# A change to a kernel

A Trainium2 kernel in raw Bass. Each change is traced through the code before it is run; then its result is given, and at the end why.

## The inputs

From the reference program:

~~~python
D_MODEL = 1024
BATCH = 1
SEQ = 256
DEPTH = 2
GRID_W = 64
CTX_LEN = 256
HEAD_DIM = 64
A_HEADS = 8
A_KV_HEADS = 2
A_WINDOW = 128
A_BLOCK = 128
B_HEADS = 8
NA_ROWS = 8
NA_COLS = 16
QA_W = A_HEADS * HEAD_DIM
KVA_W = A_KV_HEADS * HEAD_DIM
QKVB_W = B_HEADS * HEAD_DIM
EVEN_SPLITS = (QA_W, QA_W + KVA_W, QA_W + 2 * KVA_W, QA_W + 2 * KVA_W + QKVB_W, QA_W + 2 * KVA_W + 2 * QKVB_W)
EVEN_IN = QA_W + 2 * KVA_W + 3 * QKVB_W
EVEN_OUT = (A_HEADS + B_HEADS) * HEAD_DIM
C_HEADS = 16
C_Q_RANK = 384
C_KV_RANK = 256
C_NOPE = 64
C_ROPE = 32
C_V = 64
C_IN = C_Q_RANK + C_KV_RANK + C_ROPE
C_OUT = C_HEADS * C_V
Q_BLOCK = 128
D_FF = 4 * D_MODEL
N_EVEN = (DEPTH + 1) // 2
N_ODD = DEPTH // 2
ROPE_THETA = 10000.0
NORM_EPS = 1e-6
NEG_INF = -1e30
DEPTH_2 = 1
EPS = 1e-6
DN_HEADS = 4
DN_DK = 128
DN_DV = 128
DN_KEY = DN_HEADS * DN_DK
DN_VAL = DN_HEADS * DN_DV
DN_CONV = 3
CHUNK = 64
SC_WIDTH = 512
SC_CONV = 3
FN_GROUPS = 4
FN_GROUP_DIM = 128
N_BRANCH = 3
def setup_inputs(seed=0):
    out = dict(first_inputs(seed))
    for name, value in second_inputs(seed + 1).items():
        if name != "x":
            out[name + "_2"] = value
    return out
def setup_inputs(seed=0):
    import zlib
    import numpy as np
    out = dict(_drawn_inputs(seed))
    spreads = {}
    factors = {'norm_mix': 6.616,
     'a_q_norm': 8.0,
     'a_k_norm': 8.0,
     'a_sink': 8.0,
     'b_q_norm': 8.0,
     'b_k_norm': 8.0,
     'b_rpb': 8.0,
     'o_qa_norm': 8.0,
     'o_kva_norm': 6.375,
     'o_qn_nope': 8.0,
     'o_qn_rope': 8.0,
     'o_kn_nope': 8.0,
     'o_kn_rope': 8.0,
     'ctx_2': 52.552,
     'c_ctx_2': 64.0,
     'b_mod_2': 4.518,
     'norm1_g_2': 8.0,
     'dn_a_log_2': 3.57,
     'dn_dt_bias_2': 2.796,
     'dn_onorm_g_2': 200.0,
     'b_gate_2': 22.071,
     'norm2_g_2': 64.0,
     'final_g_2': 28.005,
     'w_fn_out_2': 5.574}
    for name, (base, spread) in spreads.items():
        noise = np.random.default_rng([zlib.crc32(name.encode()), seed]).standard_normal(out[name].shape)
        drawn = base * np.exp(spread * noise) if base else spread * noise
        out[name] = jnp.asarray(drawn.astype(out[name].dtype))
    for name, factor in factors.items():
        out[name] = (out[name] * factor).astype(out[name].dtype)
    return out
~~~

## The kernel

This version passes the check below. Parts that the changes do not touch are left out, as marked.

~~~python
from contextlib import ExitStack
import numpy as np
import concourse.bass as bass
from concourse import mybir
F32 = mybir.dt.float32
F32R = mybir.dt.float32r
ALU = mybir.AluOpType
ACT = mybir.ActivationFunctionType
AX = mybir.AxisListType
P = 128
D = 1024
DC = D // P
# ... lines 13 to 17 left out
GRID = 64
# ... lines 19 to 25 left out
DN_HEADS = 4
# ... lines 27 to 29 left out
LEVELS = [1, 2, 4, 8, 16, 32, 64]
PART = 8
PARTS = 4
MAIN_BANKS = 6
# ... lines 34 to 46 left out
SHARED, N_SHARED = columns([("ident", P), ("ones", P), ("eps", 1)])
# ... lines 48 to 68 left out
def const_arrays():
# ... lines 70 to 82 left out
    first = np.clip(q % GRID - 8, 0, GRID - 16)
# ... lines 84 to 112 left out
WEIGHTS = {
# ... lines 114 to 123 left out
def build(nc, dram, out):
    with ExitStack() as ctx:
# ... lines 126 to 128 left out
        def sem(name):
            if name not in sems:
                sems[name] = ctx.enter_context(nc.semaphore(name))
            return sems[name]
# ... lines 133 to 151 left out
        ident = shared[:, SHARED["ident"]]
        ones = shared[:, SHARED["ones"]]
# ... lines 154 to 161 left out
        def k2(name):
            return consts[:, C2[name]]
# ... lines 164 to 177 left out
        qk = take(13, TOK)
        v0 = take(4, 640)
        near = take(8, 2 * LAT)
        prob = [take(TOK) for _ in range(4)]
        probT = [take(TOK) for _ in range(3)]
# ... lines 183 to 190 left out
        prob1 = [take(TOK) for _ in range(4)]
        probT1 = [take(TOK) for _ in range(3)]
        rtmp1 = take(2, LAT)
        placed = [0]
        def split_tensor(name, *shape, at=None):
            n = int(np.prod(shape))
            if at is None:
# ... lines 198 to 211 left out
        for name, chunks, width in (("mlp0", 8, TOK), ("mlp1", 16, LAT), ("ffn", FF2 // P, LAT)):
            first = placed[0] + (0 if name == "ffn" else 3 * TOK)
            HID[name] = [split_tensor(f"{name}_hidden_{part}", chunks, width, at=first + n * chunks * width)
# ... lines 215 to 221 left out
        kT = take(DN_HEADS, TOK)
        qT = take(DN_HEADS, LAT)
        vT = take(DN_HEADS, TOK)
        Y = vT
# ... lines 226 to 228 left out
        conv = early[:, 2048:3584].rearrange("p (a b) -> p a b", b=512)
        Amat = early[:, 0:2048].rearrange("p (a b) -> p a b", b=512)
        attnT = early[:, 2048:4096].rearrange("p (a b) -> p a b", b=512)
        ktok = take(4, 512)
        vtok = [h[:, 2 * t:2 * t + 2, LAT:TOK] for t in range(4)]
        otok = scb.rearrange("p a b -> p (a b)").rearrange("p (a b) -> p a b", b=512)
        decay = take(8)
        beta, gl, G, tG, eG, eGL, eKD, nG, nbeG = (take(4, 8) for _ in range(9))
        dtmp = take(3, 4, 8)
# ... lines 238 to 249 stand in the diff
        take(3, 4 * LAT)
        gates = take(24, LAT)
        onT = take(4, LAT)
        merged = take(8, LAT)
        psum_filled = [sem(f"psum_filled{b}") for b in range(8)]
        psum_drained = [sem(f"psum_drained{b}") for b in range(8)]
        groups = {}
        opened = [0]
        stream = []
        parts = []
        weights_in = [sem(f"weights_in{r}") for r in range(RING)]
        def filled(eng, tag):
            b, n = groups[tag]
            eng.wait_ge(psum_filled[b], n + 1)
        def drained(eng, tag):
            b, n = groups[tag]
            eng.wait_ge(psum_drained[b], n + 1)
        def bank(tag):
            return banks[groups[tag][0]]
        def free(tag):
            return psum_drained[groups[tag][0]]
        def even_units():
            units = []
            for c in range(8):
                for hf in range(2):
                    rows = slice(hf * HD, hf * HD + HD)
                    for t in range(4):
                        a = c < 4
# ... lines 278 to 286 left out
                        units.append(dict(
                            q=qk[rows, c, t * P:(t + 1) * P], k=qk[rows, kc, lo:TOK], n=TOK - lo, bias=bias,
# ... lines 289 to 308 left out
        def even_items():
            return [dict(tag=("even", i), rows=slice(0, P), w=TOK, mat=k0("pair"), scale=1.0,
                         outs=[(slice(0, P), par("gain_even")[:, i:i + 1], qk[:, i, :])]) for i in range(13)]
# ... lines 312 to 323 left out
        ROPE = {
            "even": ([qk[:, c, 0:LAT] for c in (0, 1, 2, 3, 12)], slice(0, P), k0("rot"), k0("cos"), k0("sin"), rtmp,
# ... lines 326 to 334 left out
        block = ctx.enter_context(nc.Block())
        @block.tensor
        def _(pe):
            mm = nc.tensor.matmul
            def open_group(tag, which=None):
                if which is None:
                    g = opened[0]
                    opened[0] += 1
                    b, n = g % MAIN_BANKS, g // MAIN_BANKS
                else:
                    b = MAIN_BANKS + which % 2
                    n = sum(1 for t in groups.values() if t[0] == b)
                groups[tag] = (b, n)
                if n:
                    pe.wait_ge(psum_drained[b], n)
                return banks[b]
            def close(ins, tag):
                ins.then_inc(psum_filled[groups[tag][0]], 1)
            def take_block(name, blk):
                n = len(stream)
                stream.append([name, blk, None])
                pe.wait_ge(weights_in[n % RING], 16 * (n // RING + 1))
                rows, cols, _ = WEIGHTS[name]
                kc = rows // P
                return ring[n % RING][:, 0:kc * cols].rearrange("p (k c) -> p k c", c=cols)
            def release_block(tag):
                stream[-1][2] = tag
            def product(tag, kc, lhsT, rhs, rows=slice(0, P), width=TOK, before=None):
                b = open_group(tag)
                for k in range(kc):
                    if before:
                        before(k)
                    last = mm(b[rows, 0:width], lhsT(k), rhs(k), start=k == 0, stop=k == kc - 1)
                close(last, tag)
# ... lines 369 to 379 left out
            def split_linear(name, blocks, hi, lo, width, tag, before=None):
                rows, cols, _ = WEIGHTS[name]
                kc = rows // P
                m = 0
                for blk in blocks:
                    stream.append([name, blk, None])
                    for mi in range(cols // P):
                        t = tag(m)
                        b = open_group(t)
                        for k0 in range(0, kc, PART):
# ... lines 390 to 394 left out
                            for k in range(k0, k0 + n):
# ... lines 396 to 398 left out
                                mm(b[:, 0:width], wh, hi(k), start=k == 0, stop=False)
                                mm(b[:, 0:width], wh, lo(k), start=False, stop=False)
                                last = mm(b[:, 0:width], wl, hi(k), start=False, stop=k == kc - 1)
# ... lines 402 to 406 left out
                        close(last, t)
# ... lines 408 to 411 left out
            def ada_turn():
# ... lines 413 to 415 left out
                b = open_group(("adaT", n, blk))
                for mi in range(4):
                    ins = nc.tensor.transpose(b[:, 2 * mi:2 * mi + 2], ada_row[0:2, 0, mi * P:(mi + 1) * P],
                                              ident[0:2, 0:2])
                close(ins, ("adaT", n, blk))
            def ada_step():
# ... lines 422 to 427 left out
                b = open_group(("ada", n, blk))
                for k in range(DC):
                    last = mm(b[0:2, :], cond[:, n // 2, k, :], w[:, k, :], start=k == 0, stop=k == DC - 1)
                close(last, ("ada", n, blk))
                release_block(("ada", n, blk))
            def norm(name, width):
                t = (name, "ss")
                b = open_group(t)
                for c in range(DC):
                    pe.wait_ge(sem(f"{name}_sq"), c + 1)
                    ins = mm(b[:, 0:width], ones, sq[:, c % 2, 0:width], start=c == 0, stop=c == DC - 1)
                    if c < DC - 1:
                        ins.then_inc(sem(f"{name}_used"), 1)
                close(ins, t)
            def mean_of(name, i):
# ... lines 443 to 445 left out
                b = open_group(t)
                close(mm(b[it["rows"], 0:it["w"]], it["mat"], sq[it["rows"], i % 2, 0:it["w"]],
                         start=True, stop=True), t)
            def rope(name, i):
                acts, rows, swap, _, _, _, src = ROPE[name]
                pe.wait_ge(sem(f"{name}_scaled"), src[i][1] + 1)
                t = (name, "rot", i)
                b = open_group(t)
                close(mm(b[rows, 0:LAT], swap, acts[i], start=True, stop=True), t)
            def attention(name):
# ... lines 456 to 458 left out
                for i in range(n + lag + 1):
                    if i < n:
                        u = units[i]
                        t = (name, "s", i)
                        b = open_group(t)
                        ins = mm(b[:, 0:u["n"]], u["q"], u["k"], start=True, stop=u["bias"] is None)
                        if u["bias"] is not None:
                            ins = mm(b[:, 0:LAT], ident, u["bias"], start=False, stop=True)
                        close(ins, t)
                    if lag <= i < n + lag:
# ... lines 469 to 472 left out
                        b = open_group(t)
                        for kt in range(u["n"] // P):
                            ins = nc.tensor.transpose(b[:, kt * P:(kt + 1) * P],
                                                      a["prob"][j % 4][:, kt * P:(kt + 1) * P], ident)
# ... lines 477 to 559 left out
            for name, n, width in (("cq", 3, LAT), ("ckv", 2, TOK)):
                t = (name, "ss")
                b = open_group(t)
                for i in range(n):
                    pe.wait_ge(sem(f"{name}_sq"), i + 1)
                    ins = mm(b[:, 0:width], ones, sq[:, i % 2, 0:width], start=i == 0, stop=i == n - 1)
                    if i < n - 1:
                        ins.then_inc(sem(f"{name}_used"), 1)
                close(ins, t)
# ... lines 569 to 632 left out
            for i in range(8):
                pe.wait_ge(sem("l2_sq"), i + 1)
                width = TOK if i < 4 else LAT
                product(("l2", i), 1, lambda k: ones, lambda k: sq[:, i % 2, 0:width], width=width)
            pe.wait_ge(sem("g_ready"), 1)
            for t in range(4):
                b = open_group(("G", t))
                mm(b[:, 0:4], k2("until0"), gl[:, t, 0:4], start=True, stop=True)
                mm(b[:, 4:8], k2("until1"), gl[:, t, 4:8], start=True, stop=True)
                close(mm(b[:, 8:16], ones, gl[:, t, :], start=True, stop=True), ("G", t))
            for g in range(4):
                product(("f1", g), 2, lambda k: fu[:, k, g * P:(g + 1) * P],
                        lambda k: k2("dft_tok")[:, k * 512:(k + 1) * 512],
                        before=(lambda k: drained(pe, ("fu", k))) if g == 0 else None)
            for g in range(4):
                drained(pe, ("f1", g))
                b = open_group(("f2", g))
                mm(b[:, 0:LAT], k2("dft_cos"), fAS[:, g % 2, 0:LAT], start=True, stop=False)
                close(mm(b[:, 0:LAT], k2("dft_nsin"), fAS[:, g % 2, LAT:], start=False, stop=True), ("f2", g))
            for name, src, ready in (("kt", kT, "k_unit"), ("vt", vT, "v_silu")):
                for t in range(4):
                    pe.wait_ge(sem(ready), 4)
                    b = open_group((name, t))
                    for hd in range(DN_HEADS):
# ... lines 657 to 664 stand in the diff
            def hs(hd):
# ... lines 666 to 689 stand in the diff
            for s in range(4):
                for d in range(2):
                    t = SCAN[d][s]
                    n = 2 * s + d
                    if s:
                        drained(pe, ("S", d, s - 1))
                        heads(("ks", d, s), lambda hd: kT[:, hd, t * P:(t + 1) * P], lambda hd: S[d][:, hs(hd)])
                    if t < 2:
                        heads(("o1", d, s), lambda hd: qT[:, hd, t * P:(t + 1) * P], lambda hd: S[d][:, hs(hd)])
                    if s == 0:
                        pe.wait_ge(sem("TT_ready"), 8)
                for d in range(2):
# ... lines 702 to 704 left out
                    heads(("vn", d, s), lambda hd: TT[d][:, t, hs(hd)], lambda hd: Xb[d][:, hs(hd)])
                for d in range(2):
# ... lines 707 to 709 left out
                    if s < 3:
                        pe.wait_ge(sem("KD_ready"), n + 1)
                        heads(("S", d, s), lambda hd: KD[d][:, hs(hd)], lambda hd: VN[d][:, hs(hd)])
                    if t < 2:
                        heads(("o2", d, s), lambda hd: attnT[:, 2 * d + t, hs(hd)], lambda hd: VN[d][:, hs(hd)])
                if s < 3:
                    ada_step()
            for t in range(2):
                pe.wait_ge(sem("o_ready"), t + 1)
                b = open_group(("oT", t))
                for hd in range(DN_HEADS):
                    ins = nc.tensor.transpose(b[:, hs(hd)], otok[:, t, hs(hd)], ident)
                close(ins, ("oT", t))
            linear("gate", lambda k: h[:, k, 0:LAT], LAT)
            for i in range(4):
                pe.wait_ge(sem("on_sq"), i + 1)
                product(("on", i), 1, lambda k: ones, lambda k: sq[:, i % 2, 0:LAT], width=LAT)
# ... lines 727 to 745 left out
        def raw_part(q):
            n, at, size, _ = parts[q]
# ... lines 748 to 766 left out
        def _(sp):
            def load(dst, src, s):
                sp.dma_start(dst, src).then_inc(sem(s), 16)
            load(params[:, :], dram["params"], "consts_in")
            for n, (name, blk, tag) in enumerate(stream):
# ... lines 772 to 777 left out
                rows, cols, _ = WEIGHTS[name]
# ... lines 779 to 781 left out
        def _(act):
            A = nc.scalar.activation
            def load(dst, src, s):
                act.dma_start(dst, src).then_inc(sem(s), 16)
# ... lines 786 to 792 left out
            for n, name in enumerate(("cond0", "cond2")):
                A(cond[:, n, :, :], par(name).rearrange("p (k s) -> p k s", s=SIDES), ACT.Silu)\
                    .then_inc(sem("cond_ready"), 1)
            def norm(name, width, chunk_ready, shift, steps=1):
                for c in range(DC):
# ... lines 798 to 800 left out
                    A(sq[:, c % 2, 0:width], x[:, c, 0:width], ACT.Square).then_inc(sem(f"{name}_sq"), 1)
                t = (name, "ss")
                filled(act, t)
                A(root[:, 0, 0:width], bank(t)[:, 0:width], ACT.Sqrt, bias=eps, scale=1.0 / D).then_inc(free(t), 1)
                if shift is None:
                    return
                for _ in range(steps):
# ... lines 808 to 819 left out
            def ada_step():
# ... lines 821 to 825 left out
                A(ada_row[0:2, 0, :], bank(("ada", n, blk))[0:2, :], ACT.Copy).then_inc(free(("ada", n, blk)), 1)
# ... lines 827 to 833 left out
            def item_root(name, i):
# ... lines 835 to 839 left out
                A(root[it["rows"], i % 2, 0:it["w"]], bank(t)[it["rows"], 0:it["w"]], ACT.Sqrt,
                  bias=eps[it["rows"], :]).then_inc(free(t), 1)
            def copy_out(tag, dst, width=TOK):
                filled(act, tag)
                A(dst, bank(tag)[:, 0:width], ACT.Copy).then_inc(free(tag), 1)
            split = [0]
            def split_until(end):
                while split[0] < end:
# ... lines 848 to 852 left out
                    A(split_part(w_hi, q), raw_part(q), ACT.Copy).then_inc(sem("w_hi_ready"), 1)
# ... lines 854 to 860 left out
            def mlp(name, width, func, end):
# ... lines 862 to 864 left out
                def high(f):
# ... lines 866 to 868 left out
                    A(HID[name][0][:, f % keep, :], relu[name][:, f % 3, 0:width], ACT.Copy).then_inc(sem(f"{name}_hidhi"), 1)
                for step, i in mlp_groups(name):
# ... lines 871 to 878 left out
                    ins.then_inc(free(tag) if name == "ffn" else sem(f"{name}_relu"), 1)
# ... lines 880 to 886 left out
            def attention(name):
# ... lines 888 to 890 left out
                for i in range(n + lag + 1):
                    if i < n:
# ... lines 893 to 897 left out
                        A(a["prob"][i % 4][:, 0:u["n"]], bank(t)[:, 0:u["n"]], ACT.Exp, bias=stat[:, 1, i:i + 1],
                          scale=a["scale"], accum_out=stat[:, 2, i:i + 1]).then_inc(free(t), 1)
# ... lines 900 to 902 left out
                    if lag <= i < n + lag:
# ... lines 904 to 909 left out
                        A(a["probT"][j % 3][:, 0:w], bank(t)[:, 0:w], ACT.Copy).then_inc(free(t), 1)
# ... lines 911 to 933 left out
            for name, n, width, rank in (("cq", 3, LAT, Q_RANK), ("ckv", 2, TOK, KV_RANK)):
                for i in range(n):
# ... lines 936 to 940 left out
                    A(sq[:, i % 2, 0:width], bank((name, i))[:, 0:width], ACT.Square).then_inc(sem(f"{name}_sq"), 1)
            for at, (name, width, rank) in enumerate((("cq", LAT, Q_RANK), ("ckv", TOK, KV_RANK))):
                t = (name, "ss")
                filled(act, t)
                A(root[:, at, 0:width], bank(t)[:, 0:width], ACT.Sqrt, bias=eps, scale=1.0 / rank).then_inc(free(t), 1)
# ... lines 946 to 980 left out
            A(beta, gsum[:, :, 0:8], ACT.Sigmoid).then_inc(sem("gate_parts"), 1)
            A(dtmp[:, 1], dtmp[:, 1], ACT.Exp, scale=-1.0).then_inc(sem("act_chain"), 1)
            A(decay[:, 0:8], par("a_log"), ACT.Exp).then_inc(sem("gate_parts"), 1)
            act.wait_ge(sem("act_chain"), 1)
            A(dtmp[:, 2], dtmp[:, 1], ACT.Ln, bias=1.0).then_inc(sem("gate_parts"), 1)
            for i in range(12):
                name, dst, width = (("k", kT, TOK), ("v", vT, TOK), ("q", qT, LAT))[i // 4]
                act.wait_ge(sem("conv"), i + 1)
                A(dst[:, i % 4, 0:width], conv[:, i % 3, 0:width], ACT.Silu).then_inc(sem(f"{name}_silu"), 1)
            for i in range(4):
                filled(act, ("z", i))
                A(zs[:, i, :], bank(("z", i))[:, 0:LAT], ACT.Silu).then_inc(free(("z", i)), 1)
# ... lines 993 to 998 left out
            for i in range(9):
                if i < 8:
                    src = kT[:, i, :] if i < 4 else qT[:, i - 4, :]
# ... lines 1002 to 1005 left out
                    A(sq[:, i % 2, 0:width], src, ACT.Square).then_inc(sem("l2_sq"), 1)
                if i:
# ... lines 1008 to 1012 left out
                    A(root[:, j % 2, 0:width], bank(("l2", j))[:, 0:width], ACT.Sqrt, bias=eps)\
                        .then_inc(free(("l2", j)), 1)
            act.wait_ge(sem("G_parts"), 1)
            A(eG, G, ACT.Exp).then_inc(sem("G_exp"), 1)
            A(eGL, tG, ACT.Exp).then_inc(sem("G_exp"), 1)
            A(eKD, dtmp[:, 0], ACT.Exp).then_inc(sem("G_exp"), 1)
# ... lines 1019 to 1022 left out
                if g:
                    copy_out(("f2", g - 1), fnT[:, g - 1, :], LAT)
            copy_out(("f2", 3), fnT[:, 3, :], LAT)
            for t in range(4):
                copy_out(("kt", t), ktok[:, t, :])
            for t in range(4):
                filled(act, ("vt", t))
                A(vtok[t], bank(("vt", t))[:, :].rearrange("p (a b) -> p a b", b=LAT), ACT.Copy).then_inc(free(("vt", t)), 1)
            for t in range(4):
                for d in range(2):
# ... lines 1033 to 1045 stand in the diff
                li, t = divmod(n, 4)
                if n >= 2:
                    pl, pt = divmod(n - 2, 4)
                    filled(act, ("ti" if pl < len(LEVELS) - 1 else "tt", pl, pt))
                copy_out(("u", li, t), ubuf[:, n % 2, :])
            for s in range(4):
                for d in range(2):
                    if s:
                        filled(act, ("o2" if SCAN[d][s - 1] < 2 else "S", d, s - 1))
                    else:
                        act.wait_ge(sem("TT_ready"), 8)
                        filled(act, ("tt", len(LEVELS) - 1, 3))
# ... lines 1058 to 1060 left out
            for i in range(24):
# ... lines 1062 to 1064 left out
                A(gates[:, i, :], bank(("gate", i))[:, 0:LAT], ACT.Sigmoid, bias=par("b_gate")[:, i:i + 1])\
                    .then_inc(free(("gate", i)), 1)
            for i in range(5):
                if i < 4:
# ... lines 1069 to 1071 left out
                    A(sq[:, i % 2, 0:LAT], onT[:, i, :], ACT.Square).then_inc(sem("on_sq"), 1)
                if i:
# ... lines 1074 to 1076 left out
                    A(root[:, (i - 1) % 2, 0:LAT], bank(("on", i - 1))[:, 0:LAT], ACT.Sqrt, bias=eps, scale=1.0 / P)\
                        .then_inc(free(("on", i - 1)), 1)
# ... lines 1079 to 1088 left out
        def _(dve):
            V = nc.vector
            count = [0]
            def link(ins):
                count[0] += 1
                ins.then_inc(sem("vector_chain"), 1)
                dve.wait_ge(sem("vector_chain"), count[0])
            ada = [0]
            def ada_turn():
# ... lines 1098 to 1102 left out
                V.tensor_tensor(mod[n][:, cols, :], bank(t)[:, 0:8].rearrange("p (m s) -> p m s", s=SIDES),
                                par(f"ada_b{n}").rearrange("p (m s) -> p m s", s=SIDES)[:, cols, :], ALU.add)\
                    .then_inc(free(t), 1)
            def ada_gains(n, at):
# ... lines 1107 to 1109 left out
                link(V.scalar_tensor_tensor(out=gains[n][:, 8 * at:8 * at + 8, :],
                                            in0=mod[n][:, 8 + 24 * at:16 + 24 * at, :], scalar=1.0,
                                            in1=g[:, 8 * at:8 * at + 8, :], op0=ALU.add, op1=ALU.mult))
# ... lines 1113 to 1121 left out
            def residual(name, n, at, width):
                for c in range(DC):
                    t = (name, c)
                    filled(dve, t)
                    for s in range(width // LAT):
                        cols = slice(s * LAT, (s + 1) * LAT)
                        ins = V.scalar_tensor_tensor(out=x[:, c, cols], in0=bank(t)[:, cols],
                                                     scalar=mod[n][:, at + c, s:s + 1], in1=x[:, c, cols],
                                                     op0=ALU.mult, op1=ALU.add)
                    ins.then_inc(free(t), 1)
            def item_scale(name, i):
# ... lines 1133 to 1136 left out
                for n, (rows, gain, dst) in enumerate(it["outs"]):
                    ins = V.scalar_tensor_tensor(out=dst, in0=bank(it["tag"])[rows, 0:it["w"]], scalar=gain,
# ... lines 1139 to 1141 left out
                V.engine_nop().then_inc(sem(f"{name}_scaled"), 1)
                V.engine_nop().then_inc(free(it["tag"]), 1)
            def rope(name, i):
                acts, rows, _, cos, sin, tmp, src = ROPE[name]
                t = (name, "rot", i)
                filled(dve, t)
                V.tensor_tensor(tmp[rows, i % 2, :], bank(t)[rows, 0:LAT], sin[rows, :], ALU.mult)\
                    .then_inc(free(t), 1)
# ... lines 1150 to 1152 left out
                V.tensor_tensor(acts[i], acts[i], tmp[rows, i % 2, :], ALU.add).then_inc(sem(f"{name}_roped"), 1)
                dve.wait_ge(sem(f"{name}_roped"), i + 1)
            def attention(name):
# ... lines 1156 to 1159 left out
                for i in range(n + lag + 2):
                    if i < n:
# ... lines 1162 to 1164 left out
                        link(V.reduce_max(stat[:, 0, i:i + 1], bank(t)[:, 0:u["n"]], AX.X))
                        if u["sink"] is None:
# ... lines 1167 to 1182 left out
                    if i >= lag + 2 and units[i - lag - 2]["last"]:
                        c = units[i - lag - 2]["c"]
                        dve.wait_ge(sem(f"{name}_pv"), i - lag - 1)
                        V.tensor_copy(h[:, c, 0:a["width"]], bank((name, "o", c))[:, 0:a["width"]])\
                            .then_inc(free((name, "o", c)), 1)
# ... lines 1188 to 1222 left out
            def mlp(name, width, end, n):
# ... lines 1224 to 1230 left out
                for step, i in mlp_groups(name):
                    if step == "up":
# ... lines 1233 to 1239 left out
                        V.tensor_tensor(relu[name][:, i % 3, 0:width], bank(tb)[:, 0:width], relu[name][:, i % 3, 0:width],
                                        ALU.mult).then_inc(free(tb), 1)
                        drained(dve, tb)
                        V.engine_nop().then_inc(sem(f"{name}_full"), 1)
# ... lines 1244 to 1247 left out
                    else:
# ... lines 1249 to 1256 left out
                        ins.then_inc(free(t), 1)
# ... lines 1258 to 1268 left out
            V.engine_nop().then_inc(sem("near_ready"), 1)
# ... lines 1270 to 1289 left out
            for at, (name, n, width, dst) in enumerate((("cq", 3, LAT, cq), ("ckv", 2, TOK, ckv))):
                drained(dve, (name, "ss"))
                link(V.reciprocal(root[:, at, 0:width], root[:, at, 0:width]))
                for i in range(n):
                    t = (name, i)
                    link(V.scalar_tensor_tensor(out=dst[:, i, :], in0=bank(t)[:, 0:width],
                                                scalar=par(f"gain_{name}")[:, i:i + 1], in1=root[:, at, 0:width],
                                                op0=ALU.mult, op1=ALU.mult))
                    V.engine_nop().then_inc(free(t), 1)
                    V.engine_nop().then_inc(sem(f"{name}_scaled"), 1)
# ... lines 1300 to 1322 left out
            for t in range(4):
                filled(dve, ("ba", t))
                V.tensor_copy(gsum[:, t, :], bank(("ba", t))[:, 0:16]).then_inc(free(("ba", t)), 1)
                drained(dve, ("ba", t))
                link(V.tensor_tensor(dtmp[:, 0, t, :], gsum[:, t, 8:16], par("dt_bias"), ALU.add))
# ... lines 1328 to 1332 left out
            link(V.tensor_tensor(dtmp[:, 0], dtmp[:, 0], dtmp[:, 2], ALU.add))
# ... lines 1334 to 1336 left out
            V.engine_nop().then_inc(sem("g_ready"), 1)
            def conv3(dst, src, taps, width, first):
                link(first(dst[:, 0:width], src[:, 0:width], taps[:, 1:2]))
                for tap, d0, s0 in ((0, 1, 0), (2, 0, 1)):
                    o = dst[:, 0:LAT].rearrange("p (r c) -> p r c", c=GRID)[:, :, d0:d0 + GRID - 1]
                    i = src[:, 0:LAT].rearrange("p (r c) -> p r c", c=GRID)[:, :, s0:s0 + GRID - 1]
                    ins = V.scalar_tensor_tensor(out=o, in0=i, scalar=taps[:, tap:tap + 1], in1=o,
                                                 op0=ALU.mult, op1=ALU.add)
                    if width == TOK:
                        o = dst[:, LAT + d0:TOK - 1 + d0]
                        i = src[:, LAT + s0:TOK - 1 + s0]
                        link(ins)
                        ins = V.scalar_tensor_tensor(out=o, in0=i, scalar=taps[:, tap:tap + 1], in1=o,
                                                     op0=ALU.mult, op1=ALU.add)
# ... lines 1351 to 1354 left out
            for i in range(12):
# ... lines 1356 to 1362 left out
                V.engine_nop().then_inc(sem("conv"), 1)
                V.engine_nop().then_inc(free(t), 1)
            taps = par("conv_sc").rearrange("p (c t) -> p c t", t=3)
            for i in range(4):
# ... lines 1367 to 1370 left out
                V.tensor_tensor(conv[:, 0, 0:LAT], bank(("sx", i))[:, 0:LAT], scx[:, i, :], ALU.mult)\
                    .then_inc(free(("sx", i)), 1)
# ... lines 1373 to 1378 left out
            for i in range(8):
# ... lines 1380 to 1383 left out
                a = kT[:, i, :] if i < 4 else qT[:, i - 4, :]
                V.scalar_tensor_tensor(out=a, in0=a, scalar=1.0 if i < 4 else P ** -0.5, in1=root[:, i % 2, 0:width],
                                       op0=ALU.mult, op1=ALU.mult).then_inc(sem(f"{name}_unit"), 1)
            for t in range(4):
                filled(dve, ("G", t))
                V.tensor_copy(gsum[:, t, :], bank(("G", t))[:, 0:16]).then_inc(free(("G", t)), 1)
                drained(dve, ("G", t))
            V.tensor_copy(G, gsum[:, :, 0:8])
            link(V.tensor_copy(tG, gsum[:, :, 8:16]))
            link(V.tensor_scalar(nG, G, -1.0, None, ALU.mult))
            link(V.tensor_tensor(dtmp[:, 0], tG, G, ALU.subtract))
            V.engine_nop().then_inc(sem("G_parts"), 1)
            dve.wait_ge(sem("G_exp"), 3)
            dve.wait_ge(sem("gate_parts"), 3)
            link(V.tensor_tensor(nbeG, beta, eG, ALU.mult))
            link(V.tensor_scalar(nbeG, nbeG, -1.0, None, ALU.mult))
            link(V.memset(otok[:, :, :], 0.0))
            def hs(hd):
                return slice(hd * P, (hd + 1) * P)
            def by_head(a):
# ... lines 1404 to 1446 stand in the diff
                V.tensor_tensor(Y[:, t, :], Y[:, t, :], bank(("tt", li, t))[:, :], ALU.subtract)\
# ... lines 1448 to 1470 stand in the diff
                    V.tensor_tensor(by_head(TT[d][:, t, :]), by_head(Y[:, t, :]), spread(k2(f"until{d}")), ALU.mult)\
                        .then_inc(sem("TT_ready"), 1)
            for s in range(4):
                for d in range(2):
                    t = SCAN[d][s]
                    def col(a, hd):
                        return a[:, t, 4 * d + hd:4 * d + hd + 1]
                    if s:
                        filled(dve, ("vn", d, s - 1))
# ... lines 1480 to 1482 left out
                    dst = Xb[d] if s == 0 else BV[d]
                    for hd in range(DN_HEADS):
                        ins = V.tensor_scalar(dst[:, hs(hd)], vtok[t][:, hd // 2, (hd % 2) * P:(hd % 2 + 1) * P],
                                              col(beta, hd), None, ALU.mult)
                    link(ins)
                    if s == 0:
                        V.engine_nop().then_inc(sem("X_ready"), 1)
                    if s < 3:
                        for hd in range(DN_HEADS):
                            ins = V.tensor_scalar(KD[d][:, hs(hd)], ktok[:, t, hs(hd)], col(eKD, hd), None, ALU.mult)
                        link(ins)
                        V.engine_nop().then_inc(sem("KD_ready"), 1)
                if s:
                    for d in range(2):
                        t = SCAN[d][s]
                        filled(dve, ("ks", d, s))
                        for hd in range(DN_HEADS):
                            ins = V.scalar_tensor_tensor(out=Xb[d][:, hs(hd)], in0=bank(("ks", d, s))[:, hs(hd)],
                                                         scalar=col(nbeG, hd), in1=BV[d][:, hs(hd)],
                                                         op0=ALU.mult, op1=ALU.add)
                        link(ins)
                        V.engine_nop().then_inc(free(("ks", d, s)), 1)
                        V.engine_nop().then_inc(sem("X_ready"), 1)
                for d in range(2):
                    t = SCAN[d][s]
                    if t < 2:
                        filled(dve, ("o1", d, s))
                        for hd in range(DN_HEADS):
                            ins = V.scalar_tensor_tensor(out=otok[:, t, hs(hd)], in0=bank(("o1", d, s))[:, hs(hd)],
                                                         scalar=col(eG, hd), in1=otok[:, t, hs(hd)],
                                                         op0=ALU.mult, op1=ALU.add)
                        link(ins)
                        V.engine_nop().then_inc(free(("o1", d, s)), 1)
                for d in range(2):
                    t = SCAN[d][s]
                    if s < 3:
                        filled(dve, ("S", d, s))
                        for hd in range(DN_HEADS):
                            if s == 0:
                                ins = V.tensor_copy(S[d][:, hs(hd)], bank(("S", d, s))[:, hs(hd)])
                            else:
                                ins = V.scalar_tensor_tensor(out=S[d][:, hs(hd)], in0=S[d][:, hs(hd)],
                                                             scalar=col(eGL, hd), in1=bank(("S", d, s))[:, hs(hd)],
                                                             op0=ALU.mult, op1=ALU.add)
                        link(ins)
                        V.engine_nop().then_inc(free(("S", d, s)), 1)
                    if t < 2:
                        filled(dve, ("o2", d, s))
                        link(V.tensor_tensor(otok[:, t, :], otok[:, t, :], bank(("o2", d, s))[:, :], ALU.add))
                        V.engine_nop().then_inc(free(("o2", d, s)), 1)
                if s < 3:
                    ada_turn()
            V.engine_nop().then_inc(sem("o_ready"), 1)
            V.engine_nop().then_inc(sem("o_ready"), 1)
            for t in range(2):
                filled(dve, ("oT", t))
                V.tensor_copy(onT[:, :, t * P:(t + 1) * P], by_head(bank(("oT", t))[:, :])).then_inc(free(("oT", t)), 1)
# ... lines 1540 to 1546 left out
            for at, name in ((8, "sc_out"), (16, "fn_out"), (0, "dn_out")):
                for c in range(DC):
# ... lines 1549 to 1551 left out
                    V.tensor_tensor(gates[:, at + c, :], gates[:, at + c, :], bank(t)[:, 0:LAT], ALU.mult)\
                        .then_inc(free(t), 1)
                    if name == "dn_out":
# ... lines 1555 to 1557 left out
                        link(V.tensor_tensor(merged[:, c, :], gates[:, c, :], gates[:, 8 + c, :], ALU.add))
                        V.tensor_tensor(merged[:, c, :], merged[:, c, :], gates[:, 16 + c, :], ALU.add)\
# ... lines 1560 to 1572 left out
        def _(pool):
            pool.wait_ge(sem("kr_roped"), 1)
            for hd in range(MLA_HEADS):
                nc.gpsimd.tensor_copy(k1h[64:96, hd, :], krope[64:96, :]).then_inc(sem("kr_copied"), 1)
            drained(pool, ("vt", 3))
            for t in range(4):
                for hd in range(DN_HEADS):
                    nc.gpsimd.tensor_copy(X[:, t, hd * P:(hd + 1) * P], ident)
                    ins = nc.gpsimd.tensor_copy(Y[:, t, hd * P:(hd + 1) * P], ident)
                ins.then_inc(sem("inv_start"), 1)
            pool.wait_ge(sem("inv_start"), 4)
            def by_head(a):
# ... lines 1585 to 1602 stand in the diff
    a = {k: np.ascontiguousarray(np.asarray(v)) for k, v in inputs.items()}
    def feature_major(t):
        return t.T.reshape(-1, P, t.shape[0]).transpose(1, 0, 2)
    def column(v):
        return v.reshape(-1, P).T
    def rows(v):
        return np.broadcast_to(v.reshape(1, -1), (P, v.size))
    def twice(v):
        return np.repeat(column(v), 2, axis=1)
# ... lines 1612 to 1680 left out
~~~

## The check

Each version is built for the chip and then run in the instruction-level simulator with its race detector on. The run must end, and the outputs must be finite and agree with the reference within bounds. A version can fail by a data race, a semaphore race, a deadlock, NaN or inf, wrong values, a read of memory that it has not written, or a refusal by the build. The simulator fills memory that was never written with NaN and refuses most reads of bytes that still belong to an earlier tile. The race detector takes semaphore waits and drains, with what follows from them, as order. Queue order serves between TensorE's matmuls and transposes, except in the row-tile case below; on another engine it does not order a compute instruction's write after an earlier compute instruction's read, whatever the distance. It also counts as data races, when nothing orders them, two engines on one PSUM bank and 32-partition quadrant, reads included; two matmuls from different row tiles of one tiling mode into one bank and quadrant; and two Pool instructions in which different Q7 cores both read or both write the same 16 partitions, the cores being counted from each operand's start partition. A wait on an engine's compute instruction covers its earlier compute instructions. Most reads of SBUF or PSUM bytes last written under another tensor's name are refused, padding included.

## Change 1, to the kernel above

~~~diff
--- before.py
+++ after.py
@@ -238,12 +238,10 @@
         gsum = take(4, 16)
         X = take(4, 512)
         work = take(12 * 512)
-        diagG = work[:, 0:512]
-        zA, zB, zC = (work[:, n * 512:(n + 1) * 512] for n in range(1, 4))
-        lev = work[:, 2048:3072].rearrange("p (a b) -> p a b", b=512)
-        YR = work[:, 3072:4096].rearrange("p (a b) -> p a b", b=512)
-        XR = work[:, 4096:5120].rearrange("p (a b) -> p a b", b=512)
-        ubuf = work[:, 5120:6144].rearrange("p (a b) -> p a b", b=512)
+        def slots(first, n):
+            return work[:, first * 512:(first + n) * 512].rearrange("p (a b) -> p a b", b=512)
+        diagG, zA, zB, zC = slots(0, 2), slots(2, 2), slots(4, 2), work[:, 6 * 512:7 * 512]
+        XR, YR, lev, ubuf = slots(0, 4), slots(4, 3), slots(7, 3), slots(10, 2)
         TT = [Amat, X]
         Xb, VN, KD, BV, S = ([work[:, (2 * n + d) * 512:(2 * n + d + 1) * 512] for d in range(2)] for n in range(5))
         take = carve()
@@ -657,8 +655,8 @@
                         ins = nc.tensor.transpose(b[:, hd * P:(hd + 1) * P], src[:, hd, t * P:(t + 1) * P], ident)
                     close(ins, (name, t))
             pe.wait_ge(sem("q_unit"), 4)
-            def heads(tag, lhsT, rhs):
-                b = open_group(tag)
+            def heads(tag, lhsT, rhs, which=None):
+                b = open_group(tag, which)
                 for hd in range(DN_HEADS):
                     ins = mm(b[:, hd * P:(hd + 1) * P], lhsT(hd), rhs(hd), start=True, stop=True)
                 close(ins, tag)
@@ -666,24 +664,26 @@
                 return slice(hd * P, (hd + 1) * P)
             def level_products(n):
                 li, t = divmod(n, 4)
+                pe.wait_ge(sem("XR_ready"), n + 1)
                 drained(pe, ("u", li, t))
-                heads(("tt", li, t), lambda hd: XR[:, n % 2, hs(hd)], lambda hd: ubuf[:, n % 2, hs(hd)])
+                heads(("tt", li, t), lambda hd: XR[:, t, hs(hd)], lambda hd: ubuf[:, n % 2, hs(hd)])
                 if li < len(LEVELS) - 1:
-                    heads(("ti", li, t), lambda hd: ubuf[:, n % 2, hs(hd)], lambda hd: XR[:, n % 2, hs(hd)])
+                    heads(("ti", li, t), lambda hd: ubuf[:, n % 2, hs(hd)], lambda hd: XR[:, t, hs(hd)])
             for t in range(4):
-                heads(("kk", t), lambda hd: kT[:, hd, t * P:(t + 1) * P], lambda hd: kT[:, hd, t * P:(t + 1) * P])
+                heads(("kk", t), lambda hd: kT[:, hd, t * P:(t + 1) * P], lambda hd: kT[:, hd, t * P:(t + 1) * P],
+                      which=t)
                 if t < 2:
                     heads(("qk", t), lambda hd: kT[:, hd, t * P:(t + 1) * P], lambda hd: qT[:, hd, t * P:(t + 1) * P])
                 for d in range(2):
                     pe.wait_ge(sem("diag"), 2 * t + d + 1)
                     b = open_group(("Gb", d, t))
-                    close(mm(b[:, :], ones, diagG, start=True, stop=True), ("Gb", d, t))
+                    close(mm(b[:, :], ones, diagG[:, d, :], start=True, stop=True), ("Gb", d, t))
             for li in range(len(LEVELS)):
                 for t in range(4):
                     n = li * 4 + t
-                    pe.wait_ge(sem("level"), n + 1)
+                    pe.wait_ge(sem("lev_ready"), n + 1)
                     pe.wait_ge(sem("YR_ready"), n + 1)
-                    heads(("u", li, t), lambda hd: lev[:, n % 2, hs(hd)], lambda hd: YR[:, n % 2, hs(hd)])
+                    heads(("u", li, t), lambda hd: lev[:, n % 3, hs(hd)], lambda hd: YR[:, n % 3, hs(hd)])
                     if n:
                         level_products(n - 1)
             level_products(4 * len(LEVELS) - 1)
@@ -1033,13 +1033,13 @@
                     n = 2 * t + d
                     act.wait_ge(sem("zA"), n + 1)
                     for hd in range(DN_HEADS):
-                        ins = A(zA[:, hd * P:(hd + 1) * P], zA[:, hd * P:(hd + 1) * P], ACT.Exp,
+                        ins = A(zA[:, d, hd * P:(hd + 1) * P], zA[:, d, hd * P:(hd + 1) * P], ACT.Exp,
                                 bias=G[:, t, 4 * d + hd:4 * d + hd + 1], scale=-1.0)
                     ins.then_inc(sem("decayA"), 1)
                     if t < 2:
                         act.wait_ge(sem("zB"), n + 1)
                         for hd in range(DN_HEADS):
-                            ins = A(zB[:, hd * P:(hd + 1) * P], zB[:, hd * P:(hd + 1) * P], ACT.Exp,
+                            ins = A(zB[:, d, hd * P:(hd + 1) * P], zB[:, d, hd * P:(hd + 1) * P], ACT.Exp,
                                     bias=nG[:, t, 4 * d + hd:4 * d + hd + 1])
                         ins.then_inc(sem("decayB"), 1)
             for n in range(4 * len(LEVELS)):
@@ -1404,43 +1404,54 @@
                 return a.rearrange("p (h c) -> p h c", c=P)
             def spread(m):
                 return m.unsqueeze(1).to_broadcast([P, DN_HEADS, P])
-            for t in range(4):
-                for d in range(2):
-                    n = 2 * t + d
-                    if n:
-                        filled(dve, ("Gb", (n - 1) % 2, (n - 1) // 2))
-                    for hd in range(DN_HEADS):
-                        ins = V.tensor_scalar(diagG[:, hs(hd)], ident, G[:, t, 4 * d + hd:4 * d + hd + 1], None, ALU.mult)
-                    link(ins)
-                    V.engine_nop().then_inc(sem("diag"), 1)
-                    tg, tk = ("Gb", d, t), ("kk", t)
-                    filled(dve, tg)
-                    link(V.tensor_tensor(by_head(zA), by_head(bank(tg)[:, :]), spread(k2(f"off{d}")), ALU.add))
-                    V.engine_nop().then_inc(sem("zA"), 1)
-                    if t < 2:
-                        link(V.tensor_tensor(by_head(zB), by_head(bank(tg)[:, :]), spread(k2(f"offT{d}")), ALU.subtract))
-                        V.engine_nop().then_inc(sem("zB"), 1)
-                    V.engine_nop().then_inc(free(tg), 1)
-                    if d == 0:
-                        filled(dve, tk)
-                    dve.wait_ge(sem("decayA"), n + 1)
-                    dst = Amat[:, t, :] if d == 0 else zC
-                    for hd in range(DN_HEADS):
-                        ins = V.scalar_tensor_tensor(out=dst[:, hs(hd)], in0=bank(tk)[:, hs(hd)],
-                                                     scalar=beta[:, t, 4 * d + hd:4 * d + hd + 1], in1=zA[:, hs(hd)],
-                                                     op0=ALU.mult, op1=ALU.mult)
-                    link(ins)
+            def diagonal(n):
+                t, d = divmod(n, 2)
+                if t:
+                    filled(dve, ("Gb", d, t - 1))
+                for hd in range(DN_HEADS):
+                    ins = V.tensor_scalar(diagG[:, d, hs(hd)], ident, G[:, t, 4 * d + hd:4 * d + hd + 1], None, ALU.mult)
+                link(ins)
+                V.engine_nop().then_inc(sem("diag"), 1)
+            def masked_sums(n):
+                t, d = divmod(n, 2)
+                tg = ("Gb", d, t)
+                filled(dve, tg)
+                link(V.tensor_tensor(by_head(zA[:, d, :]), by_head(bank(tg)[:, :]), spread(k2(f"off{d}")), ALU.add))
+                V.engine_nop().then_inc(sem("zA"), 1)
+                if t < 2:
+                    link(V.tensor_tensor(by_head(zB[:, d, :]), by_head(bank(tg)[:, :]), spread(k2(f"offT{d}")),
+                                         ALU.subtract))
+                    V.engine_nop().then_inc(sem("zB"), 1)
+                V.engine_nop().then_inc(free(tg), 1)
+            def decayed(n):
+                t, d = divmod(n, 2)
+                tk, tq = ("kk", t), ("qk", t)
+                filled(dve, tk)
+                dve.wait_ge(sem("decayA"), n + 1)
+                dst = Amat[:, t, :] if d == 0 else zC
+                for hd in range(DN_HEADS):
+                    ins = V.scalar_tensor_tensor(out=dst[:, hs(hd)], in0=bank(tk)[:, hs(hd)],
+                                                 scalar=beta[:, t, 4 * d + hd:4 * d + hd + 1], in1=zA[:, d, hs(hd)],
+                                                 op0=ALU.mult, op1=ALU.mult)
+                link(ins)
+                if d:
+                    V.engine_nop().then_inc(free(tk), 1)
+                    V.tensor_tensor(Amat[:, t, :], Amat[:, t, :], zC, ALU.add).then_inc(sem("A_ready"), 1)
+                    dve.wait_ge(sem("A_ready"), t + 1)
+                if t < 2:
+                    filled(dve, tq)
+                    dve.wait_ge(sem("decayB"), n + 1)
+                    link(V.tensor_tensor(attnT[:, 2 * d + t, :], bank(tq)[:, :], zB[:, d, :], ALU.mult))
                     if d:
-                        V.engine_nop().then_inc(free(tk), 1)
-                        V.tensor_tensor(Amat[:, t, :], Amat[:, t, :], zC, ALU.add).then_inc(sem("A_ready"), 1)
-                        dve.wait_ge(sem("A_ready"), t + 1)
-                    if t < 2:
-                        tq = ("qk", t)
-                        filled(dve, tq)
-                        dve.wait_ge(sem("decayB"), n + 1)
-                        link(V.tensor_tensor(attnT[:, 2 * d + t, :], bank(tq)[:, :], zB, ALU.mult))
-                        if d:
-                            V.engine_nop().then_inc(free(tq), 1)
+                        V.engine_nop().then_inc(free(tq), 1)
+            diagonal(0)
+            for n in range(9):
+                if n < 7:
+                    diagonal(n + 1)
+                if n < 8:
+                    masked_sums(n)
+                if n:
+                    decayed(n - 1)
             def take_off(n):
                 li, t = divmod(n, 4)
                 filled(dve, ("tt", li, t))
@@ -1448,23 +1459,24 @@
                     .then_inc(free(("tt", li, t)), 1)
                 if li < len(LEVELS) - 1:
                     filled(dve, ("ti", li, t))
-                    dve.wait_ge(sem("level"), n + 1)
+                    dve.wait_ge(sem("XR_ready"), n + 1)
                     V.tensor_tensor(X[:, t, :], X[:, t, :], bank(("ti", li, t))[:, :], ALU.subtract)\
                         .then_inc(free(("ti", li, t)), 1)
             dve.wait_ge(sem("inv_start"), 4)
             for n in range(4 * len(LEVELS)):
                 li, t = divmod(n, 4)
-                if n >= 2:
-                    filled(dve, ("u", *divmod(n - 2, 4)))
+                if n >= 3:
+                    filled(dve, ("u", *divmod(n - 3, 4)))
                 if li:
                     drained(dve, ("tt", li - 1, t))
-                V.tensor_tensor(by_head(YR[:, n % 2, :]), by_head(Y[:, t, :]),
+                V.tensor_tensor(by_head(YR[:, n % 3, :]), by_head(Y[:, t, :]),
                                 spread(k2("within")[:, li * P:(li + 1) * P]), ALU.mult).then_inc(sem("YR_ready"), 1)
-                if n >= 2:
-                    take_off(n - 2)
-            take_off(4 * len(LEVELS) - 2)
-            take_off(4 * len(LEVELS) - 1)
-            dve.wait_ge(sem("level"), 4 * len(LEVELS))
+                if n >= 3:
+                    take_off(n - 3)
+            for n in range(4 * len(LEVELS) - 3, 4 * len(LEVELS)):
+                take_off(n)
+            dve.wait_ge(sem("lev_ready"), 4 * len(LEVELS))
+            dve.wait_ge(sem("XR_ready"), 4 * len(LEVELS))
             for t in range(4):
                 drained(dve, ("tt", len(LEVELS) - 1, t))
                 for d in range(2):
@@ -1585,18 +1597,24 @@
                 return a.rearrange("p (h c) -> p h c", c=P)
             def spread(name, li):
                 return k2(name)[:, li * P:(li + 1) * P].unsqueeze(1).to_broadcast([P, DN_HEADS, P])
+            def level_part(n):
+                li, t = divmod(n, 4)
+                pool.wait_ge(sem("A_ready"), t + 1)
+                if n >= 3:
+                    filled(pool, ("u", *divmod(n - 3, 4)))
+                nc.gpsimd.tensor_tensor(by_head(lev[:, n % 3, :]), by_head(Amat[:, t, :]), spread("between", li), ALU.mult)\
+                    .then_inc(sem("lev_ready"), 1)
+            level_part(0)
             for n in range(4 * len(LEVELS)):
                 li, t = divmod(n, 4)
-                if n >= 2:
-                    pl, pt = divmod(n - 2, 4)
-                    filled(pool, ("ti" if pl < len(LEVELS) - 1 else "tt", pl, pt))
+                if n < 4 * len(LEVELS) - 1:
+                    level_part(n + 1)
                 if li == 0:
-                    pool.wait_ge(sem("A_ready"), t + 1)
+                    pool.wait_ge(sem("A_ready"), 4)
                 else:
                     drained(pool, ("ti", li - 1, t))
-                nc.gpsimd.tensor_tensor(by_head(lev[:, n % 2, :]), by_head(Amat[:, t, :]), spread("between", li), ALU.mult)
-                nc.gpsimd.tensor_tensor(by_head(XR[:, n % 2, :]), by_head(X[:, t, :]), spread("within", li), ALU.mult)\
-                    .then_inc(sem("level"), 1)
+                nc.gpsimd.tensor_tensor(by_head(XR[:, t, :]), by_head(X[:, t, :]), spread("within", li), ALU.mult)\
+                    .then_inc(sem("XR_ready"), 1)
 def kernel(**inputs):
     import concourse.bacc as bacc
     from concourse.bass_utils import run_bass_kernel_spmd
~~~

### Trace

1. The diff, hunk by hunk.
 - Layout of `work` (512-column slots 0 to 11): diagG 0-1, zA 2-3, zB 4-5, zC 6; XR 0-3, YR 4-6, lev 7-9, ubuf 10-11. Xb, VN, KD, BV, S stay on 0-1, 2-3, 4-5, 6-7, 8-9.
 - PE `heads`: optional `which`.
 - PE: `kk` goes to banks 6 and 7, diagG is indexed by d, `level` splits into `lev_ready` and `XR_ready`, XR is indexed by t, lev and YR by n % 3.
 - ACT: zA and zB are indexed by d.
 - DVE diagonal phase: split into `diagonal`, `masked_sums`, `decayed`, pipelined over n = 0..8.
 - DVE level loop: lag 3 instead of 2, final waits on both new semaphores.
 - Pool: `level_part` runs one ahead, and XR waits separately.

2. Size and form. The highest slot is ubuf, columns 5120 to 6143, inside `take(12 * 512)`, so there is no growth. `zC` is a 2-D slice of 512 columns and `zA[:, d, :]` is [128, 512], which `by_head` splits. One extra semaphore name appears. No new operand is in PSUM for Pool: its two operations read Amat, X and constants in SBUF.

3. Banks of `kk`. `which=t` gives banks 6, 7, 6, 7. `open_group` counts earlier groups with that bank and waits `psum_drained[b]` for that count. kk2 therefore waits for kk0, which `V.engine_nop().then_inc(free(tk), 1)` frees in decayed(1). kk3 waits for kk1, freed in decayed(3). Each is freed exactly once, after a `link` that waits for the read. The main ring now runs qk0, Gb00, Gb10, qk1, Gb01, Gb11, Gb02, Gb12, Gb03, Gb13, u0. `groups` stores the new numbers and every waiter looks them up there.

4. Can the diagonal phase lock? DVE: diagonal(0); n=0: diagonal(1), masked_sums(0). PE needs diag >= 1 for Gb(0,0), which is met. n=1: diagonal(2) waits Gb(0,0), masked_sums(1) waits Gb(1,0) (diag 2), decayed(0) waits kk0, qk0, decayA 1. n=2: diagonal(3), masked_sums(2) needs Gb(0,1), whose diag 3 is there; decayed(1) frees kk0 and qk0. n=4: masked_sums(4) needs Gb(0,2); PE must open kk2 (kk0 drained) and Gb02, six main groups after qk0 (drained at n=2). n=6: masked_sums(6) needs kk3 (kk1 freed at n=4) and Gb03, which wants Gb10 drained. n=7: Gb13 wants qk1 drained, done at n=4 by decayed(3). n=8: decayed(7). Everything needed comes from an earlier DVE trip.

5. Races on the doubled buffers. diagG[:, d] is rewritten at t after `filled(dve, ("Gb", d, t - 1))`, so PE has read it. zA[:, d] is rewritten by masked_sums(n); its last reader is decayed(n-2), issued in trip n-1 and closed by `link`. The ACT exponentials of n-2 were covered by decayA n-1. zB[:, d] has the same pattern through decayB and the linked attnT product. ACT waits `zA` n+1, incremented after the linked sum; a higher value, left by sum n+1, concerns the other half. zC is written in odd n and read by the Amat addition, for which `dve.wait_ge(sem("A_ready"), t + 1)` waits. The order holds.

6. Does XR (slots 0-3) overwrite live diagG or zA? Pool's first XR waits `A_ready` 4, incremented in decayed(7). By then DVE has passed filled Gb(0,3) and Gb(1,3), so PE has finished with diagG; the zA reads of n=6 and n=7 are linked, and ACT's writes are covered by decayA 8. For li > 0 the wait on `ti` follows this one. YR slots 4-6 hold zB and zC, whose last DVE reads were waited for before the level loop. The lev slots 7-9 touch no diagonal buffer, so `level_part(0)` on A_ready 1 is safe there; Amat[:, 0] is complete by then, and later Amat writes go to other t.

7. Level rings. lev[n % 3]: the write for n waits `filled(pool, ("u", n-3))`, the reader of that slot. YR[n % 3]: the same wait on DVE. XR[:, t]: its readers are tt(n-4) and ti(n-4); Pool waits drained ti(n-4), and PE issued ti after tt. The Trainium skill states that TensorE matmuls complete in program order, so both have read. The last ti level is 5, and li-1 never exceeds 5. ubuf[n % 2] keeps its ACT wait on group n-2.

8. Producers. PE waits `lev_ready` n+1 and `YR_ready` n+1 for u(n), and `XR_ready` n+1 before tt(n). The removed `level` wait covered both Pool products; both replacements exist. Could Pool's lookahead make a count ambiguous? Each name counts only its own sequence, both in Pool order, and both instructions use the same partition-to-core split.

9. X and Y. take_off(n) writes X[:, t] after `XR_ready` n+1, so Pool's read is over; Pool's next read, at n+4, waits drained ti(n). Y[:, t]: YR(n) reads it and take_off(n) writes it. DVE queue order would not serve, but filled tt(n) follows u(n), which followed YR_ready n+1. YR(n+4) waits drained tt(n); is that increment already issued? take_off(n) sits in trip n+3, one earlier, so DVE cannot wait on its own future.

10. Cycle check with lag 3. Pool before XR(n) needs u(n-2) filled, for level_part(n+1). PE's u(n-2) comes after the level products of n-4, needing XR(n-4), already issued. XR(n) also needs take_off(n-4), in DVE trip n-1, which needs tt and ti of n-4, placed after u(n-3). None needs XR(n). PSUM: opening u(n) waits u(n-2), drained by ACT after ti(n-4). Opening tt(n-1) waits tt(n-3), drained in DVE trip n after YR(n), which needs only filled u(n-3) and drained tt(n-4). The longer lag still fits six banks.

11. The tail, without ti. Order: u24, tt23, ti23, u25, tt24, u26, tt25, u27, tt26, tt27. tt24 reuses tt22's bank, drained in trip 25. u26 reuses ti22's bank (trip 25). u27 reuses tt23's bank (trip 26), before YR(27). tt26 reuses ti23's bank (trip 26). tt27 reuses u25's bank, drained by ACT. The final loop covers n = 25, 26, 27. The first trips close too: u0 and u1 reuse Gb01 and Gb11, tt0 and ti0 reuse Gb02 and Gb12, all freed in the diagonal phase; u2 and tt1 reuse Gb03 and Gb13, likewise freed.

12. Handover to the scan. TT writes Amat and X; Pool's reads are covered by `lev_ready` 28 and `XR_ready` 28. Xb, VN, KD, BV and S cover XR, YR and lev slots. DVE has waited drained tt for all four t of level 6, so PE has read XR, and all u groups precede tt27. ACT writes VN only after TT_ready 8. No stale reader remains.

13. Unseen: who used banks 6 and 7 just before, and the memory that `work` aliases from earlier phases. The counting in `open_group` handles the former generically. For the latter, slots 4-5 are now first written a little earlier in the diagonal phase; no printed line shows a live reader there.

14. Weighing. No fault was found. The riskiest new access is Pool's XR write into slots 0-3 over diagG and zA, closed by `pool.wait_ge(sem("A_ready"), 4)`; next comes the three-group lag against six banks, closed by the counts in steps 10 and 11. The arithmetic is unchanged, so values should match. The forecast is a pass.

Verdict before the run: it passes the check (chance of passing: 90 in 100).

### Result

The version deadlocked.

~~~text
DeadlockException: Deadlock detected!
simulate(): machine quiescent with 22 timeline(s) still parked — deadlock:
  core 0 I-12083: parked on SemWait { wait: SyncWait { sync_type: semaphore, id: 215, ant_name: Some("zA"), wait_mode: sem_ge_imm, wait_value: Some(3), wait_reg: None }, receive_overhead_ns: 8 }
  core 0 I-15721: parked on SemWait { wait: SyncWait { sync_type: semaphore, id: 106, ant_name: Some("psum_filled6"), wait_mode: sem_ge_imm, wait_value: Some(9), wait_reg: None }, receive_overhead_ns: 11 }
  core 0 I-16995: parked on SemWait { wait: SyncWait { sync_type: semaphore, id: 231, ant_name: Some("A_ready"), wait_mode: sem_ge_imm, wait_value: Some(1), wait_reg: None }, receive_overhead_ns: 35 }
[cut]
~~~

## Trying a fix

ACT is parked on `zA` 3, which masked_sums(2) supplies, and Pool on `A_ready` 1, which decayed(1) supplies. DVE, past masked_sums(1), is therefore the one at `psum_filled6` 9, in decayed(0). `which=t` gave kk0 bank 6 and n = 8, a count of groups opened there. `filled` assumes that each of those also incremented `psum_filled6`. The attention `o` groups are awaited through `{name}_pv`, so they likely opened these banks without that increment. PE has closed kk0, since Gb(0,0) and Gb(1,0) came after it, yet 9 is out of reach. DVE needs only proof that kk(t) is complete. masked_sums(n) has already waited for Gb(d,t), issued after kk(t) on PE, so the faulty wait can go. Returning kk to the main ring would make Gb(0,1) wait for kk0, which decayed(1) frees only after masked_sums(2). No other printed `filled` names kk.

~~~diff
--- before.py
+++ after.py
@@ -1427,5 +1427,4 @@
                 t, d = divmod(n, 2)
                 tk, tq = ("kk", t), ("qk", t)
-                filled(dve, tk)
                 dve.wait_ge(sem("decayA"), n + 1)
                 dst = Amat[:, t, :] if d == 0 else zC
~~~

Every decayed(n) follows masked_sums(n), whose wait on Gb(d,t) also covers the earlier kk(t), so the read stays ordered without the unreachable count. Reuse of banks 6 and 7 still goes through `psum_drained`, which kk0 has already passed once. No semaphore or space is added. The main risk is a second fault hidden so far: an alias of `work` in left-out lines, now that diagonal(1) writes slot 1 before any Gb wait, or the lag of three. Chance of passing: 80 in 100.

The patched version passed the check.

The pass confirms that `decayed` can proceed without the kk wait and that the later phases hold; the patched version was not run on a chip. The patch cures the fault. The pass does not confirm how the earlier groups on bank 6 were closed, which the try guessed. `filled` still counts opened groups, so another caller on bank 6 or 7 could meet the same unreachable target.

## Why change 1 failed

The rule is the code's: a wait target must count the increments made. `filled` waits for n + 1 on a semaphore that only `close`, in the printed lines, raises, while `open_group` takes n from the groups opened. Before the change `kk` used the main ring, whose opened and closed counts agree. A chip would hang too (not run); the Trainium skill's page on debugging hangs names unsatisfiable semaphore waits as a cause.

The trace in hindsight. Step 3 went wrong. It quoted the opened-group count, checked only the drained side and never compared `eng.wait_ge(psum_filled[b], n + 1)` with the increments in `close`. Step 13 then dismissed the earlier users with "The counting in `open_group` handles the former generically", which holds for `psum_drained` only.

The printed attention code on DVE was the clue: it waits on `_pv` where other consumers call `filled`, yet increments `free((name, "o", c))`.

Step 4's "decayed(0) waits kk0, qk0, decayA 1" names the wait that hung (it leaves out the `decayB` wait of the same function), but took the kk0 wait as one that can be met. So its closing claim "Everything needed comes from an earlier DVE trip" falls, and with it the pass in step 14. The same step needed one more remark: Gb(d,t) follows kk(t) on PE and is awaited in `masked_sums` first, so the kk0 wait was not needed at all.

The six-bank reuse in steps 4, 10 and 11 recounts correctly; the failing run stopped before the level loop, and the patched version ran through it.

To carry over. When a group moves to a bank with its own numbering, recount both semaphores of that bank from the start of the kernel, since earlier users may raise the drained count without ever raising the filled count.
